# A change to a kernel

A Trainium2 kernel in Tile. Each change is traced through the code before it is run; then its result is given, and at the end why.

## The inputs

From the reference program:

~~~python
D_MODEL = 1024
BATCH = 1
SEQ = 1024
DEPTH = 1
CHUNK = 64
MIX_WIDTH = D_MODEL
ATTN_WIDTH = MIX_WIDTH // 2
N_HEADS = 8
HEAD_DIM = ATTN_WIDTH // N_HEADS
POOL_WIDTH = MIX_WIDTH - ATTN_WIDTH
POOL_WINDOWS = (2, 4, 8, 16)
N_POOL_GROUPS = len(POOL_WINDOWS)
POOL_GROUP = POOL_WIDTH // N_POOL_GROUPS
IN_WIDTH = 3 * ATTN_WIDTH + N_HEADS + POOL_WIDTH
D_FF = -(-(8 * D_MODEL) // (3 * 256)) * 256
Q_BLOCK = 128
EPS = 1e-6
kernel_name = "fox_pool_hybrid_block"
_drawn_inputs = setup_inputs
def setup_inputs(seed: int = 0) -> dict:
    key = jax.random.key(seed)
    ks = jax.random.split(key, 13)
    f32 = jnp.float32
    nrm = lambda k, shape, scale: jax.random.normal(k, shape, f32) * scale
    return {
        "x": jax.random.normal(ks[0], (BATCH, SEQ, D_MODEL), f32),
        "norm1_g": 1.0 + nrm(ks[1], (DEPTH, D_MODEL), 0.05),
        "w_in": nrm(ks[2], (DEPTH, D_MODEL, IN_WIDTH), D_MODEL ** -0.5),
        "b_forget": 2.0 + nrm(ks[3], (DEPTH, N_HEADS), 0.5),
        "w_pool": nrm(ks[4], (DEPTH, N_POOL_GROUPS, POOL_GROUP, POOL_GROUP), POOL_GROUP ** -0.5),
        "pool_scale": 1.0 + nrm(ks[5], (DEPTH, POOL_WIDTH), 0.1),
        "w_out": nrm(ks[6], (DEPTH, MIX_WIDTH, D_MODEL), MIX_WIDTH ** -0.5),
        "norm2_g": 1.0 + nrm(ks[7], (DEPTH, D_MODEL), 0.05),
        "w_gate": nrm(ks[8], (DEPTH, D_MODEL, D_FF), D_MODEL ** -0.5),
        "w_up": nrm(ks[9], (DEPTH, D_MODEL, D_FF), D_MODEL ** -0.5),
        "w_down": nrm(ks[10], (DEPTH, D_FF, D_MODEL), D_FF ** -0.5),
        "final_g": 1.0 + nrm(ks[11], (D_MODEL,), 0.05),
    }
def setup_inputs(seed=0):
    import zlib
    import numpy as np
    out = dict(_drawn_inputs(seed))
    spreads = {}
    factors = {}
    for name, (base, spread) in spreads.items():
        noise = np.random.default_rng([zlib.crc32(name.encode()), seed]).standard_normal(out[name].shape)
        drawn = base * np.exp(spread * noise) if base else spread * noise
        out[name] = __import__('jax').numpy.asarray(drawn.astype(out[name].dtype))
    for name, factor in factors.items():
        out[name] = (out[name] * factor).astype(out[name].dtype)
    return out
~~~

## The kernel

This version passes the check below. Parts that the changes do not touch are left out, as marked.

~~~python
from contextlib import ExitStack
import concourse.bass as bass
import concourse.tile as tile
from concourse import mybir
from concourse.masks import make_identity
from concourse._compat import with_exitstack
F32 = mybir.dt.float32
R = mybir.dt.float32r
AF = mybir.ActivationFunctionType
ALU = mybir.AluOpType
PSUM = bass.MemoryType.PSUM
DRAM = bass.MemoryType.DRAM
P = 128
S = 1024
D = 1024
NT = S // P
ND = D // P
H = 8
HD = 64
NPAIR = H // 2
AW = H * HD
F0 = 3 * AW
U0 = F0 + H
WINDOWS = (2, 4, 8, 16)
HALO = 16
D_FF = 2816
NF = D_FF // P
NG = NF // 2
EPS = 1e-6
BIG = 1e38
AUG = 4
VW = 4 * HD
def f32(ap):
    return ap.bitcast(F32)
# ... lines 35 to 51 left out
):
    nc = tc.nc
    xf, of = x[0], out[0]
    def pool(name, side="left", **kw):
        g = tc.tile_pool(name=name, bufs=1, side=side, reuse_waits="tile", **kw)
        return g
    const = ctx.enter_context(pool("const"))
    stat = ctx.enter_context(pool("stat", "right"))
    stat.tile([P, 24], F32, name="edge_right")
    ident = const.tile([P, P], F32, name="ident")
    wmask = const.tile([P, S], F32, name="wmask")
    dram = ctx.enter_context(tc.tile_pool(name="dram", bufs=1, space=DRAM))
# ... lines 64 to 66 left out
    def psum_pool(name):
        if ps_pool[0] is not None:
            ps_pool[0].__exit__(None, None, None)
        if name:
            ps_pool[0] = pool(name, space=PSUM)
            ps_pool[1] = ps_pool[0].__enter__()
    def bank(name, tag, bufs, n=1):
        shape = [P, 512] if n == 1 else [P, n, 512]
        return ps_pool[1].tile(shape, F32, tag=tag, bufs=bufs, name=name)
    neg_half = const.tile([P, 1], F32, name="neg_half")
    nc.vector.memset(neg_half, -0.5)
    first = const.tile([P, 1], F32, name="first")
# ... lines 79 to 90 left out
    rcount = const.tile([P, HALO], F32, name="rcount")
    for t in range(HALO):
        nc.gpsimd.memset(rcount[:, t : t + 1], 1.0 / (t + 1))
    pscale = const.tile([P, len(WINDOWS)], F32, name="pscale")
    const.tile([P, 56], F32, name="edge_left")
    mixd = dram.tile([ND, P, S], F32, name="mixd")
    augd = dram.tile([H, 2 * AUG, S], F32, name="augd")
    def split(hi, lo, src, eng=nc.vector):
        nc.scalar.activation(out=hi, in_=src, func=AF.Copy)
        return eng.tensor_tensor(out=lo, in0=src, in1=f32(hi), op=ALU.subtract)
    def inv_rms(pl, ss, name):
        ms = pl.tile([P, 1], F32, tag="ms", bufs=4, name=f"ms_{name}")
        nc.gpsimd.tensor_scalar(
            out=ms, in0=ss, scalar1=1.0 / D, scalar2=EPS, op0=ALU.mult, op1=ALU.add
        )
        rstd = pl.tile([P, 1], F32, tag="rstd", bufs=4, name=f"rstd_{name}")
        nc.gpsimd.tensor_tensor(out=rstd, in0=ms, in1=neg_half, op=ALU.pow)
        return rstd
    def rms_rows(pl, src, gb, dst, name, spare=False, junk=None):
        ss = pl.tile([P, 1], F32, tag="ss", bufs=4, name=f"ss_{name}")
        nc.scalar.activation(out=dst if junk is None else junk, in_=src, func=AF.Square, accum_out=ss)
        rstd = inv_rms(pl, ss, name)
        if spare:
            nc.scalar.activation(out=dst, in_=src, func=AF.Copy, scale=rstd)
            nc.gpsimd.tensor_tensor(out=dst, in0=dst, in1=gb, op=ALU.mult)
        else:
            return nc.vector.scalar_tensor_tensor(
                out=dst, in0=src, scalar=rstd, in1=gb, op0=ALU.mult, op1=ALU.mult
            )
# ... lines 120 to 132 left out
    mark = {}
    def mm3(ps, lh, ll, rh, rl, start, stop, read_open=False):
        kw = dict(skip_group_check=read_open)
        nc.tensor.matmul(ps, lh, rh, start=start, stop=False, **kw)
        nc.tensor.matmul(ps, lh, rl, start=False, stop=False, **kw)
        mark["mm"] = nc.tensor.matmul(ps, ll, rh, start=False, stop=stop, **kw)
    def wsplit(pl, src, name, tags=("wh", "wl"), nb=2, eng=nc.vector):
        wr = wpool.tile([P, 1024], F32, tag="wr", bufs=2, name=f"r_{name}")
        dst = wr if len(src.shape) == 2 else wr.rearrange("p (c e) -> p c e", e=src.shape[2])
        nc.sync.dma_start(out=dst, in_=src)
        if len(tags) == 1:
            both = pl.tile([P, 2, 1024], R, tag=tags[0], bufs=nb, name=f"hl_{name}")
            wh, wl = both[:, 0, :], both[:, 1, :]
        else:
            wh = pl.tile([P, 1024], R, tag=tags[0], bufs=nb, name=f"h_{name}")
            wl = pl.tile([P, 1024], R, tag=tags[1], bufs=nb, name=f"l_{name}")
        split(wh, wl, wr, eng)
        return wh, wl
    def page_tiles(to, name):
        pl, tags, nb = to[0], to[1] if len(to) > 1 else ("wh", "wl"), to[2] if len(to) > 2 else 2
        if len(tags) == 1:
            both = pl.tile([P, 2, 1024], R, tag=tags[0], bufs=nb, name=f"hl_{name}")
            return both[:, 0, :], both[:, 1, :]
        return tuple(pl.tile([P, 1024], R, tag=t, bufs=nb, name=f"{x}_{name}") for x, t in zip("hl", tags))
    def chunk(wt, e):
        return wt.rearrange("p (c e) -> p c e", e=e)
# ... lines 159 to 161 left out
    hTh = hpool.tile([P, ND, S], R, name="hTh")
    hTl = hpool.tile([P, ND, S], R, name="hTl")
    vpool = vpool_g.__enter__()
    vt = {}
    def vtile(p):
        vt[p] = vpool.tile([P, NT, 2, 2 * HD], R, tag=("va", "vb", "vc", "va")[p], bufs=1, name=f"v{p}")
    def vsplit(ps, tt, p0):
        for k in range(2):
            src = ps[:, k * P : (k + 1) * P].rearrange("p (h e) -> p h e", e=HD)
            vh = vt[p0 + k][:, tt, :, 0:HD]
            vl = vt[p0 + k][:, tt, :, HD : 2 * HD]
            nc.scalar.activation(out=vh, in_=src, func=AF.Copy)
            nc.vector.tensor_tensor(out=vl, in0=src, in1=f32(vh), op=ALU.subtract)
    psum_pool("ps_early")
    with pool("early", "right") as ep:
        xts = {}
        def e2(name, dt=F32):
            return ep.tile([P, HALO + S], dt, tag="e2", bufs=9, name=name)
        def xload(tt):
            xts[tt] = ep.tile([P, D], F32, tag="x", bufs=4, name=f"x{tt}") if tt < 4 else e2(f"x{tt}")[:, 0:D]
            nc.sync.dma_start(out=xts[tt], in_=xf[tt * P : (tt + 1) * P, :])
        VF = VW + H
        HC = ND // 2
        xload(0)
        gb = ep.tile([P, D], F32, name="g1b")
        nc.scalar.dma_start(out=gb, in_=norm1_g[0].partition_broadcast(P))
        wvr = ep.tile([P, ND, VW], F32, name="wvr")
        wfr = ep.tile([P, ND, H], F32, name="wfr")
        wvh = ep.tile([P, ND, VF], R, name="wvh")
        wvl = ep.tile([P, ND, VF], R, name="wvl")
# ... lines 192 to 196 left out
        for tt in range(1, NT):
            xload(tt)
        junk = ep.tile([P, D], mybir.dt.bfloat16, name="junk")
        bfb = ep.tile([P, 2 * H], F32, name="bfb")[:, 0:H]
# ... lines 201 to 207 left out
        fl = ep.tile([P, NT, H], F32, name="fl")
        copies = []
        def v_split(*quarters):
            for q in quarters:
                cs = slice(2 * q, 2 * q + 2)
                split(wvh[:, cs, 0:VW], wvl[:, cs, 0:VW], wvr[:, cs, :])
        for tt in range(NT):
# ... lines 215 to 224 left out
            if tt == 0:
                with tc.issue_after(copies[0].ins):
                    v_split(2, 3)
            ts = slice(tt * P, (tt + 1) * P)
            ps = bank(f"v01_{tt}", "s", 4)
            for c in range(ND):
# ... lines 231 to 233 left out
        def ft(name):
            return ep.tile([P, NT, H], F32, name=name)
        fa, fe, fz, fz2, fs, fm = (ft(n) for n in ("fa", "fe", "fz", "fz2", "fs", "fm"))
        nc.vector.tensor_scalar(out=fa, in0=fl, scalar1=-1.0, scalar2=None, op0=ALU.mult)
        nc.vector.tensor_tensor(out=fa, in0=fa, in1=fl, op=ALU.min)
        nc.scalar.activation(out=fe, in_=fa, func=AF.Exp)
        nc.vector.tensor_scalar(out=fz2, in0=fe, scalar1=2.0, scalar2=None, op0=ALU.add)
        nc.vector.reciprocal(out=fz2, in_=fz2)
        nc.vector.tensor_tensor(out=fz, in0=fe, in1=fz2, op=ALU.mult)
        nc.vector.tensor_tensor(out=fz2, in0=fz, in1=fz, op=ALU.mult)
        nc.vector.tensor_scalar(
            out=fs, in0=fz2, scalar1=1.0 / 17, scalar2=1.0 / 15, op0=ALU.mult, op1=ALU.add
        )
        for n in range(13, 0, -2):
            nc.vector.tensor_tensor(out=fs, in0=fs, in1=fz2, op=ALU.mult)
            nc.vector.tensor_scalar(out=fs, in0=fs, scalar1=1.0 / n, scalar2=None, op0=ALU.add)
        nc.vector.tensor_tensor(out=fs, in0=fs, in1=fz, op=ALU.mult)
        nc.vector.tensor_scalar(out=fm, in0=fl, scalar1=0.0, scalar2=None, op0=ALU.min)
        nc.vector.scalar_tensor_tensor(
            out=fs, in0=fs, scalar=-2.0, in1=fm, op0=ALU.mult, op1=ALU.add
        )
        def decay():
            lfT = []
            for a in range(2):
                lfT.append(bank(f"lf{a}", "t", 4))
                for tt in range(4):
                    nc.tensor.transpose(lfT[a][0:H, tt * P : (tt + 1) * P], fs[:, 4 * a + tt, :], ident)
            def row(name, dt=F32):
                return ep.tile([P, S], dt, tag="x", bufs=4, name=name)[0:H, :]
            one, cc = row("one"), row("cc")
            zero = wmask[0:H, 0:512]
            chl = [row("chi", R), row("clo", R)]
            nc.gpsimd.memset(one, 1.0)
            for a in range(2):
# ... lines 268 to 272 left out
            for n in range(2):
                chl.append(row(("nhi", "nlo")[n], R))
                nc.scalar.activation(out=chl[2 + n], in_=f32(chl[n]), func=AF.Copy, scale=-1.0)
            rows = [one, one, f32(chl[2]), f32(chl[3]), f32(chl[0]), f32(chl[1]), one, one]
            for n, row in enumerate(rows):
                (nc.sync if row is one else nc.gpsimd).dma_start(out=augd[:, n, :], in_=row)
        def mix(g):
            (ph, pl), (wph, wpl) = phl[g], wps[g]
            for tb in range(2):
                ts = slice(tb * 512, (tb + 1) * 512)
                ps = bank(f"m{g}_{tb}", *(("s", 4) if g > 1 else rotate("tp", 2)))
                mm3(ps, wph, wpl, ph[:, ts], pl[:, ts], True, True)
                if g > 1:
                    mo = e2(f"mo{g}_{tb}")[:, 0:512]
                else:
                    mo = ap_.tile([P, 512], F32, tag="th", bufs=3, name=f"mo{g}_{tb}")
                nc.scalar.activation(out=mo, in_=ps, func=AF.Copy, scale=pscale[:, g : g + 1])
                nc.sync.dma_start(out=mixd[NPAIR + g, :, ts], in_=mo)
        us, pfs, phl, wps = {}, {}, {}, {}
        def group_project(g, mid=None):
            wh, wl = wsplit(wpool, w_in_r[:, :, U0 + g * P : U0 + (g + 1) * P], f"u{g}", eng=nc.gpsimd)
            wh, wl = chunk(wh, P), chunk(wl, P)
            wpr = ep.tile([P, P], F32, tag="wpr", bufs=2, name=f"wpr{g}")
            nc.sync.dma_start(out=wpr, in_=w_pool[0, g])
            wpp, nb = (ep, 2) if g > 1 else (hpool, 2)
            wps[g] = [wpp.tile([P, P], R, tag=t, bufs=nb, name=f"{t}{g}") for t in ("wph", "wpl")]
# ... lines 299 to 301 left out
            for tb in range(2):
                ts = slice(tb * 512, (tb + 1) * 512)
                ps = bank(f"u{g}_{tb}", "s", 4)
                for c in range(ND):
                    mm3(ps, wh[:, c, :], wl[:, c, :], hTh[:, c, ts], hTl[:, c, ts], c == 0, c == ND - 1)
                nc.scalar.activation(out=u[:, HALO + tb * 512 : HALO + (tb + 1) * 512], in_=ps, func=AF.Copy)
                if mid and tb == 0:
                    mid()
        def group_pool(g, eng):
# ... lines 311 to 321 left out
            nc.vector.scalar_tensor_tensor(
                out=pf[:, HALO:S], in0=prev[:, 2 * HALO :], scalar=1.0 / w, in1=u[:, 2 * HALO :],
                op0=ALU.mult, op1=ALU.subtract,
            )
            nc.vector.tensor_tensor(
                out=pf[:, 0 : w - 1], in0=prev[:, HALO : HALO + w - 1], in1=rcount[:, 0 : w - 1], op=ALU.mult
            )
            nc.vector.tensor_scalar(
                out=pf[:, w - 1 : HALO], in0=prev[:, HALO + w - 1 : 2 * HALO], scalar1=1.0 / w, scalar2=None,
                op0=ALU.mult,
            )
            nc.vector.tensor_tensor(
                out=pf[:, 0:HALO], in0=pf[:, 0:HALO], in1=u[:, HALO : 2 * HALO], op=ALU.subtract
            )
        def group_split(g, tiles):
            phl[g] = [t[:, 0:S] for t in tiles]
            split(*phl[g], pfs[g][:, 0:S])
        def early_split(g):
            group_split(g, [e2(f"ph{g}", R), e2(f"pl{g}", R)])
        pf01 = vpool.tile([P, 2, S], F32, tag="vc", bufs=1, name="pf01")
# ... lines 342 to 346 left out
        early_split(3)
        group_project(0, lambda: mix(3))
        group_pool(1, nc.vector)
        early_split(2)
# ... lines 351 to 354 left out
    def rotate(tag, n):
        turns[tag] += 1
        return f"{tag}{turns[tag] % n}", 1
# ... lines 358 to 360 left out
    def stack(name, j):
        return ap_.tile([P, S], R, tag=f"st{j}", bufs=6, name=name)
    def project(p, between=None):
# ... lines 364 to 367 left out
        for kind in range(2):
# ... lines 369 to 372 left out
            if staged:
                lows = wpool.tile([P, 2, 512], R, tag="wr", bufs=2, name=f"lo{kind}_{p}")
# ... lines 375 to 382 left out
            for tb in range(2):
                ts = slice(tb * 512, (tb + 1) * 512)
                ps = bank(f"qk{kind}_{p}_{tb}", "m", 2)
                for c in range(ND):
# ... lines 387 to 389 left out
                hi = ap_.tile([P, 512], R, tag="hi", bufs=2, name=f"hi{kind}_{p}_{tb}")
                nc.scalar.activation(out=hi, in_=ps, func=AF.Copy, scale=sc)
                if staged:
                    nc.vector.scalar_tensor_tensor(
                        out=lows[:, tb, :], in0=ps, scalar=sc, in1=f32(hi), op0=ALU.mult, op1=ALU.subtract
                    )
                for j in range(2):
                    js = slice(j * HD, (j + 1) * HD)
                    upper, lower = one[j][HD : 2 * HD, ts], two[j][0:HD, ts]
                    nc.sync.dma_start(out=f32(one[j][0:HD, ts]), in_=f32(hi[js, :]))
# ... lines 400 to 403 left out
                    else:
                        nc.vector.scalar_tensor_tensor(
                            out=low, in0=ps[js, :], scalar=sc, in1=f32(hi[js, :]), op0=ALU.mult, op1=ALU.subtract
                        )
                yield
    def project_v23():
# ... lines 410 to 417 left out
        for tt in range(NT):
            ts = slice(tt * P, (tt + 1) * P)
            ps = bank(f"v23_{tt}", "m", 2)
            for c in range(ND):
# ... lines 422 to 431 left out
    def scores(h, i):
# ... lines 433 to 435 left out
        n = (i + 1) * P
        ts = slice(i * P, (i + 1) * P)
        pr = ap_.tile([P, (2 * (i // 2) + 2) * P], F32, tag=f"pr{i // 2}", bufs=2, name=f"p{h}_{i}")
        mn = 3e38
        for n0 in range(0, n, 512):
            n1 = min(n, n0 + 512)
            z = bank(f"z{h}_{i}_{n0}", *rotate("z", 3))[:, : n1 - n0]
            nc.tensor.matmul(z, q1[:, ts], k1[:, n0:n1], start=True, stop=False)
            nc.tensor.matmul(z, q2[0 : HD + AUG, ts], k2[0 : HD + AUG, n0:n1], start=False, stop=True)
            now = ap_.tile([P, 1], F32, tag="mn", bufs=8, name=f"mn{h}_{i}_{n0}")
            nc.vector.tensor_tensor_reduce(
                out=pr[:, n0:n1], in0=z, in1=wmask[:, S - n + n0 : S - n + n1], scale=1.0, scalar=mn,
                op0=ALU.add, op1=ALU.min, accum_out=now,
            )
            mn = now
        rs = ap_.tile([P, 1], F32, tag="rs", bufs=4, name=f"rs{h}_{i}")
        nc.scalar.activation(out=pr[:, :n], in_=pr[:, :n], func=AF.Exp, scale=-1.0, bias=mn, accum_out=rs)
        rr = ap_.tile([P, 1], F32, tag="rr", bufs=4, name=f"rr{h}_{i}")
        nc.vector.reciprocal(out=rr, in_=rs)
        nc.gpsimd.tensor_scalar(
            out=pr[:, :n], in0=pr[:, :n], scalar1=rr, scalar2=1.0, op0=ALU.mult, op1=ALU.mult
        )
        probs[h, i] = pr
    def turn(h, sb, pc):
# ... lines 460 to 462 left out
        for s in (2 * pc, 2 * pc + 1):
            first = 0 if s <= 2 * sb else 1
            spans.append((s, w, first))
            for a in range(first, 2):
                nc.tensor.transpose(tp[:, w : w + P], probs[h, 2 * sb + a][:, s * P : (s + 1) * P], ident)
                w += P
        th = ap_.tile([P, 512], R, tag="th", bufs=3, name=f"th{h}_{sb}_{pc}")
        tl = ap_.tile([P, 512], R, tag="tl", bufs=3, name=f"tl{h}_{sb}_{pc}")
        nc.scalar.activation(out=th[:, :w], in_=tp[:, :w], func=AF.Copy)
        nc.vector.tensor_tensor(out=tl[:, :w], in0=tp[:, :w], in1=f32(th[:, :w]), op=ALU.subtract)
        return spans, th, tl
    def values(h, sb, po, piece):
        p, j = divmod(h, 2)
        spans, th, tl = piece
        for s, o, first in spans:
            wd = (2 - first) * P
            for part in (th, tl):
                mark["pv"] = nc.tensor.matmul(
                    po[:, first * P : 2 * P], vt[p][:, s, j, :], part[:, o : o + wd],
                    start=(s == 0 and part is th), stop=(s == 2 * sb + 1 and part is tl),
                )
    def combine(h, sb, po):
        p, j = divmod(h, 2)
        mine = slice(j * HD, (j + 1) * HD)
        other = slice((1 - j) * HD, (2 - j) * HD)
        tmp = ap_.tile([P, 256], F32, tag="tmp", bufs=2, name=f"tmp{h}_{sb}")
        at = ap_.tile([P, 256], F32, tag="at", bufs=2, name=f"at{h}_{sb}")
        nc.scalar.activation(out=tmp[mine, :], in_=po[other, 0:256], func=AF.Copy)
        nc.vector.tensor_tensor(out=at[mine, :], in0=po[mine, 0:256], in1=tmp[mine, :], op=ALU.add)
        nc.sync.dma_start(out=mixd[p, mine, sb * 256 : (sb + 1) * 256], in_=at[mine, :])
    NSB = NT // 2
    jobs = [(h, sb) for h in range(H) for sb in range(NSB)]
    AHEAD = {0: [], 1: [], 2: [], 3: []}
    def job_steps(n):
# ... lines 497 to 505 left out
        held = []
        def tr(pc):
            held.append(turn(h, sb, pc))
        def pv(pc):
            values(h, sb, po, held[pc])
        t_steps = [[lambda pc=pc: tr(pc)] for pc in range(sb + 1)]
        for pc in range(sb + 1):
            if pc + 1 <= sb:
                t_steps[pc + 1].append(lambda pc=pc: pv(pc))
            else:
                t_steps.append([lambda pc=pc: pv(pc), lambda: combine(h, sb, po)])
        z_steps = [[lambda t=t: scores(*t)] for t in nxt]
        while t_steps or z_steps:
            if t_steps:
# ... lines 520 to 524 left out
    LOOK = 1
    begun = set()
    def attend(p, fill, counts, drain=True):
# ... lines 528 to 533 left out
        for n in range(2 * NSB):
            steps = job_steps(2 * NSB * p + n)
            quota = counts[n]
            given = 0
            for k, step in enumerate(steps):
                for f in step:
                    f()
                want = quota * (k + 1) // len(steps)
                while given < want and next(fill, StopIteration) is not StopIteration:
                    given += 1
        if drain:
            for _ in fill:
                pass
    for n, _ in enumerate(project(0)):
        if n in (1, 9):
            g = 1 if n == 1 else 0
# ... lines 550 to 552 left out
    def both(*gens):
        for g in gens:
            yield from g
    attend(0, project(1), [5, 4, 4, 3, 8, 6, 6, 0])
    attend(1, both(project(2), project_v23()), [10, 7, 6, 8, 10, 8, 12, 0])
    W, VB, VC = (wpool,), (vpool, ("vb",), 1), (vpool, ("vc",), 1)
    ST0, ST1 = (ap_, ("st0", "st0"), 6), (ap_, ("st1", "st1"), 6)
    raw_pages = {}
    def raw_page(kind, c, pl, tag):
        t = raw_pages[kind, c] = pl.tile([P, 1024], F32, tag=tag, bufs=2, name=f"r_{kind}{c}")
        nc.sync.dma_start(out=t, in_=mixd[c] if kind == "mix" else w_out[0, c * P : (c + 1) * P, :])
    def split_page(kind, c, to, eng):
        pages = page_tiles(to, f"{kind}{c}")
        split(*pages, raw_pages.pop((kind, c)), eng)
        return pages
    ahead = {}
    def first_chunk():
        for kind, to in (("mix", VB), ("wo", W)):
            raw_page(kind, NPAIR, wpool, "wr")
            ahead[kind] = [split_page(kind, NPAIR, to, nc.gpsimd)]
        raw_page("mix", NPAIR + 1, wpool, "wr")
    attend(2, project(3, first_chunk), [5, 2, 1, 6, 14, 7, 7, 1])
    hpool_g.__exit__(None, None, None)
    ORDER = (0, 4, 1, 5, 2, 3, 6, 7)
    xw = ctx.enter_context(pool("xw"))
    XW = (("r1", 2), ("r0", 2), ("s1", 1), ("s2", 1), ("s3", 1), ("s4", 1))
    def xw_tile(tag, name, shape=None):
        return xw.tile(list(shape or (P, dict(XW)[tag], 1024)), F32, tag=tag, bufs=1, name=name)
    def xw_rows(order, name):
        rows, left = {}, list(order)
        for tag, n in XW:
            t = xw_tile(tag, f"{name}_{tag}")
            for k in range(n):
                rows[left.pop(0)] = t[:, k, :]
        return rows
    x2 = xw_rows([tt for a in range(NT // 2) for tt in (a, a + NT // 2)], "x2")
    junk2 = xw.tile([P, D], mybir.dt.bfloat16, name="junk2")
    x2d = [dram.tile([P, D], F32, name=f"x2d{tt}") for tt in range(NT)]
    def x2_load(tt):
        nc.sync.dma_start(out=x2[tt], in_=xf[tt * P : (tt + 1) * P, :])
    op_g = pool("outp")
    op = op_g.__enter__()
    row_banks = [("m", 2)]
    row_count = [0]
    def rows2(lhs, rhs, tt, name):
        ts = slice(tt * P, (tt + 1) * P)
        for hf in range(2):
            hs = slice(hf * 512, (hf + 1) * 512)
            ps = bank(f"{name}_{tt}_{hf}", *row_banks[row_count[0] % len(row_banks)])
            row_count[0] += 1
            for n, ((lh, ll), (rh, rl)) in enumerate(zip(lhs, rhs)):
                mm3(ps, lh[:, ts], ll[:, ts], rh[:, hs], rl[:, hs], n == 0, n == len(lhs) - 1)
            nc.vector.tensor_tensor(out=x2[tt][:, hs], in0=ps, in1=x2[tt][:, hs], op=ALU.add)
            yield
    M, O = (op, ("mh", "ml")), (op, ("oh", "ol"))
    last = {}
    def first_rows():
# ... lines 610 to 615 left out
        for kind, c, tag in (("wo", 6, "oh"), ("mix", 6, "ml"), ("wo", 7, "mh"), ("mix", 7, "ol")):
            raw_page(kind, c, op, tag)
        later = [
            ("wo", 6, VC, nc.vector), ("mix", 6, ST0, nc.gpsimd), ("wo", 7, W, nc.vector),
            ("mix", 7, ST1, nc.gpsimd), ("wo", 0, ST0, nc.vector), ("mix", 0, VB, nc.gpsimd),
        ]
        for n, tt in enumerate(ORDER):
            if n + 2 < NT:
                x2_load(ORDER[n + 2])
            if n == 2:
                raw_page("wo", 0, wpool, "wr")
                raw_page("mix", 0, wpool, "wr")
            yield from rows2(lhs, rhs, tt, "o4")
            if n < len(later):
                kind, c, to, eng = later[n]
                second[kind].append(split_page(kind, c, to, eng))
    second = dict(mix=[], wo=[])
    def second_rows():
        for k, (kind, c, to) in enumerate(
            (("wo", 1, O), ("mix", 1, M), ("wo", 2, O), ("mix", 2, M), ("wo", 3, W))
        ):
            raw_page(kind, c, wpool, "wr")
            last.setdefault(dict(wo="rhs", mix="lhs")[kind], []).append(split_page(kind, c, to, nc.gpsimd))
        for tt in ORDER:
            yield from rows2(second["mix"], second["wo"], tt, "o6")
    fill = both(first_rows(), second_rows())
    attend(3, fill, [3, 3, 4, 4, 4, 4, 3, 2], drain=False)
    def page(tag, name):
        return [wpool.tile([P, 1024], R, tag=t, bufs=2, name=f"{name}_{x}") for t, x in zip(tag, "hl")]
    def mix_halves(c):
        raw = vpool.tile([P, 2, 1024], F32, tag="va", bufs=1, name=f"r_mix{c}")[:, 0, :]
        hi, lo = page(("wr", "wr"), f"mix{c}")
        halves = [slice(a * 512, (a + 1) * 512) for a in range(2)]
        for hs in halves:
            nc.sync.dma_start(out=raw[:, hs], in_=mixd[c][:, hs])
        for hs in halves:
            split(hi[:, hs], lo[:, hs], raw[:, hs])
        return hi, lo
    last["lhs"].append(mix_halves(3))
    gb2 = wmask
    nc.sync.dma_start(out=gb2, in_=norm2_g[0].partition_broadcast(P))
    def last_row(tt):
        for hf, _ in enumerate(rows2(last["lhs"], last["rhs"], tt, "o2")):
            hs = slice(hf * 512, (hf + 1) * 512)
            mark["store", tt, hf] = nc.sync.dma_start(out=x2d[tt][:, hs], in_=x2[tt][:, hs])
    def norm2(tt):
        return rms_rows(stat, x2[tt], gb2, x2[tt], f"b{tt}", junk=junk2)
    with tc.issue_after(mark["pv"].ins):
        for _ in fill:
            pass
    last_row(ORDER[0])
    norm2(ORDER[0])
    late_g.__exit__(None, None, None)
    blk_g = pool("blk", "right")
    blk = blk_g.__enter__()
    KEYS = ("b11", "b21", "t2", "t3", "t1", "b22", "t4")
    IN_V = dict(b22h="va", t4h="vb", t4l="vc")
    def blk_tile(key, shape, dt, name):
        pl, tag = (vpool, IN_V[key]) if key in IN_V else (blk, key)
        return pl.tile(shape, dt, tag=tag, bufs=1, name=name)
    wgu = [w[0].rearrange("(c p) f -> p c f", p=P) for w in (w_gate, w_up)]
    BANKS = dict(zip([(c, n) for c in ("c1", "c2", "c3") for n in range(2)], ("z0", "z1", "z2", "tp0", "tp1", "po")))
    tbank = {}
    TURNS = dict(zip(ORDER, ("c3", "c2", "c1", "c3", "c1", "c2", "c3")))
    def turn2(tt):
        for a in range(2):
            at = (BANKS[TURNS[tt], a], 1) if tt != ORDER[-1] else ("m", 2)
            z = tbank[tt, a] = bank(f"tr{a}_b{tt}", *at)
            for c in range(4):
                d0 = (4 * a + c) * P
                mark["turn", tt] = nc.tensor.transpose(z[:, c * P : (c + 1) * P], x2[tt][:, d0 : d0 + P], ident)
    def place(key, a, src, eng):
        ts = slice(a * P, (a + 1) * P)
        hi, lo = (t[:, :, ts] for t in blocks[key])
        return split(hi, lo, src.rearrange("p (c t) -> p c t", t=P), eng)
    def upper_blocks(a):
        place("b11", a, tbank[a, 0], nc.vector)
        place("b21", a, tbank[a, 1], nc.vector)
        for n in range(2):
            nc.scalar.activation(out=x2[a][:, n * 512 : (n + 1) * 512], in_=tbank[a, n], func=AF.Copy)
    def lower_steps(b):
        a = b - NT // 2
        b12, b22 = tbank[b, 0], tbank[b, 1]
        t1, t4 = x2[a][:, 0:512], x2[a][:, 512:D]
        t2, t3 = x2[b][:, 0:512], x2[b][:, 512:D]
        late_row = b in ORDER[-2:]
        def sub(out, in0, in1):
            return lambda: nc.vector.tensor_tensor(out=out, in0=in0, in1=in1, op=ALU.subtract)
        def copied():
            nc.scalar.activation(out=t3, in_=b12, func=AF.Copy)
            return sub(t3, b22, t3)()
        def block(key, src, eng):
            return lambda: place(key, a, src, eng)
        return dict(
            t1=sub(t1, b12, t1), t2=sub(t2, b22, t1), t3=copied, t4=sub(t4, t4, t2),
            T1=block("t1", t1, nc.gpsimd), T2=block("t2", t2, nc.vector if late_row else nc.gpsimd),
            T3=block("t3", t3, nc.gpsimd), T4=block("t4", t4, nc.gpsimd), B=block("b22", b22, nc.vector),
        )
    def lower_blocks(b):
        steps = lower_steps(b)
        for k in ("t1", "t2", "T2", "T1", "t3", "B", "T3", "t4", "T4"):
            steps[k]()
    def turned_blocks(tt):
        (upper_blocks if tt < NT // 2 else lower_blocks)(tt)
    FIRST = ("P1", "P2", "P6", "P5", "P7", "P3", "P4")
    PRODUCTS = ("P1", "P2", "P6", "P7", "P5", "P3", "P4")
    BLOCK = dict(P1="b11", P2="b21", P6="t2", P7="t3", P5="t1", P3="b22", P4="t4")
    BANK = dict(P1="c1", P6="c1", P5="c1", P3="c1", P2="c2", P7="c3", P4="c3")
    FRESH = ("P1", "P2", "P7")
    CLOSING = ("P2", "P3", "P4")
    pages = {}
    count = [0]
    banks = {}
    def gu_page(name, src, raw=None):
        n = count[0]
        count[0] += 1
        hi, lo = page((("wh", "wl"), ("wh", "wl"), ("wr", "wr"))[n % 3], name)
        h2, l2 = (t.rearrange("p (g e) -> p g e", g=2) for t in (hi, lo))
        if raw:
            r = vpool.tile([P, 2, 1024], F32, tag=raw, bufs=1, name=f"r_{name}")[:, :, 0:512]
# ... lines 736 to 738 left out
        if isinstance(src, list):
            for g in range(2):
                mark["page"] = split(h2[:, g, :], l2[:, g, :], src[g])
        else:
            mark["page"] = split(h2, l2, src, nc.gpsimd if raw else nc.vector)
        return hi, lo
    def product(j, k, n, cs=range(ND // 2)):
        if k in FRESH and 0 in cs:
            banks[BANK[k], n] = bank(f"gu{j}_{k}{n}", BANKS[BANK[k], n], 1)
        ps = banks[BANK[k], n]
        bh, bl = blocks[BLOCK[k]]
        wh, wl = pages[j, k]
        for c in cs:
            ws = slice(n * 512 + c * P, n * 512 + (c + 1) * P)
            mm3(
                ps, wh[:, ws], wl[:, ws], bh[:, c, :], bl[:, c, :],
                k in FRESH and c == 0, k in CLOSING and c == ND // 2 - 1, True,
            )
# ... lines 757 to 760 left out
    def gu_raw(j, f, halves=(0, 1)):
        if 0 in halves:
            raws[j, f] = xw_tile(f"r{f if j else 1 - f}", f"r{f}_{j}")
        f0 = (2 * j + f) * P
        cs = slice(halves[0] * 4, halves[-1] * 4 + 4)
        for n in range(2):
            dst = raws[j, f][:, n, :].rearrange("p (c e) -> p c e", e=P)
            nc.sync.dma_start(out=dst[:, cs, :], in_=wgu[n][:, cs, f0 : f0 + P])
    for n, tt in enumerate(ORDER):
        if n:
            last_row(tt)
            if n < NT - 1:
                norm2(tt)
                turn2(ORDER[n - 1])
                turned_blocks(ORDER[n - 1])
    for a in range(2):
        with tc.issue_after(mark["store", ORDER[4 + a], 1].ins):
            gu_raw(0, 0, (a,))
    gu_raw(0, 1)
    op_g.__exit__(None, None, None)
    with tc.issue_after(mark["mm"].ins):
        product(0, "P1", 0)
    turn2(ORDER[-2])
    with tc.issue_after(mark["turn", ORDER[-2]].ins):
        product(0, "P1", 1)
    work_g = pool("work")
    wk = work_g.__enter__()
    hsd = {(k, j): dram.tile([P, 512], F32, name=f"hsd{k}_{j}") for k in PRODUCTS for j in range(NG)}
    def wk_tile(tag, bufs, name):
        return wk.tile([P, 512], F32, tag=tag, bufs=bufs, name=name)
    def gu_parts(j):
        r0, r1 = raws[j, 0], raws[j, 1]
        return r0[:, :, 0:512], r0[:, :, 512:1024], r1[:, :, 0:512], r1[:, :, 512:1024]
    def gu_sums(j):
        a11, a12, a21, a22 = gu_parts(j)
        s1, s2, s3, s4 = (xw_tile(f"s{i}", f"s{i}_{j}", (P, 2, 512)) for i in (1, 2, 3, 4))
        g = nc.gpsimd.tensor_tensor
        g(out=s1, in0=a21, in1=a22, op=ALU.add)
        g(out=s2, in0=s1, in1=a11, op=ALU.subtract)
        g(out=s3, in0=a11, in1=a21, op=ALU.subtract)
        g(out=s4, in0=a12, in1=s2, op=ALU.subtract)
        return dict(P1=a11, P2=a12, P6=s2, P7=s3, P5=s1, P3=s4, P4=a22)
    a11, a12, a21, a22 = gu_parts(0)
    s1, s2 = ([wk_tile("h", 10, f"s{i}_0{n}") for n in range(2)] for i in (1, 2))
    operands = {0: dict(P1=a11, P2=a12, P6=s2, P5=s1, P4=a22)}
    def first_page(k):
        pages[0, k] = gu_page(f"gu0_{k}", operands[0][k])
        return mark["page"]
    def sum1(n):
        return nc.vector.tensor_tensor(out=s1[n], in0=a21[:, n, :], in1=a22[:, n, :], op=ALU.add)
    def sum2(n):
        return nc.vector.tensor_tensor(out=s2[n], in0=s1[n], in1=a11[:, n, :], op=ALU.subtract)
    def sum3():
        s3 = operands[0]["P7"] = xw_tile("s1", "s3_0", (P, 2, 512))
        return nc.vector.tensor_tensor(out=s3, in0=a11, in1=a21, op=ALU.subtract)
    def sum4(n):
        if n == 0:
            operands[0]["P3"] = xw_tile("s2", "s4_0", (P, 2, 512))
        return nc.vector.tensor_tensor(
            out=operands[0]["P3"][:, n, :], in0=a12[:, n, :], in1=s2[n], op=ALU.subtract
        )
    def step(tt, k):
        return lambda: lower_steps(tt)[k]()
    b6, b7 = ORDER[-2:]
    order = [
        lambda: first_page("P2"), step(b6, "t1"), step(b6, "t2"), lambda: norm2(b7),
        lambda: sum1(0), lambda: sum1(1), step(b6, "T1"), lambda: turn2(b7), step(b7, "t1"), step(b7, "t2"),
        lambda: sum2(0), lambda: sum2(1), step(b6, "T2"), lambda: first_page("P6"), step(b7, "T2"), step(b7, "T1"),
        step(b6, "t3"), step(b6, "B"), step(b6, "T3"), step(b7, "t3"), step(b7, "B"), step(b7, "T3"),
        step(b6, "t4"), step(b7, "t4"), step(b6, "T4"), step(b7, "T4"),
        lambda: first_page("P5"), sum3,
    ]
    at = None
    for do in order:
        with tc.issue_after(at.ins) if at else ExitStack():
            ins = do()
        if ins is not None and ins.ins.engine == mybir.EngineType.DVE:
            at = ins
    with tc.issue_after(at.ins):
        sum4(0)
        sum4(1)
    snaps = {}
    def snap(j, key, n):
        t = snaps[j, key, n] = wk_tile("su" if key == "sU2" else "sp", 2, f"sn{j}_{key}{n}")
        nc.scalar.activation(out=t, in_=banks["c1", n], func=AF.Copy)
    spills = []
    feats = {}
    def feature(j, name, key):
        t = feats[name] = wk_tile("h", 10, f"{name}_{j}")
        if key:
            spills.append((hsd[key, j], t))
        return t
    def corner(j, name, key, src, to):
        h = feature(j, name, to)
        q = wk_tile("q", 2, f"q{name}_{j}")
        if key is None:
            nc.scalar.activation(out=q, in_=banks[src, 0], func=AF.Silu)
            nc.vector.tensor_tensor(out=h, in0=banks[src, 1], in1=q, op=ALU.mult)
        else:
            nc.vector.tensor_tensor(out=q, in0=banks[src, 0], in1=snaps.pop((j, key, 0)), op=ALU.add)
            nc.scalar.activation(out=q, in_=q, func=AF.Silu)
            nc.vector.tensor_tensor(out=h, in0=banks[src, 1], in1=snaps.pop((j, key, 1)), op=ALU.add)
            nc.gpsimd.tensor_tensor(out=h, in0=h, in1=q, op=ALU.mult)
    def feature_sum(j, name, key, a, b, op):
        t = feature(j, name, key)
        eng = nc.gpsimd if j + 1 < NG else nc.vector
        eng.tensor_tensor(out=t, in0=feats[a], in1=feats[b], op=op)
    def spill(q=nc.scalar):
        while spills:
            d, h = spills.pop(0)
            q.dma_start(out=d, in_=h)
    def h22_from(j):
        return "P5" if j else "P7"
    def after(j, k):
        if k in ("P1", "P6", "P5"):
            for n in range(2):
                snap(j, dict(P1="sP1", P6="sU2", P5="sU4")[k], n)
        if k == "P2":
            with tc.issue_after(mark["page"].ins) if j == 0 else ExitStack():
                corner(j, "h11", "sP1", "c2", "P1")
        if k == h22_from(j):
            corner(j, "h22", "sU4", "c3", "P4")
        if k == "P3":
            corner(j, "h12", None, "c1", None)
            feature_sum(j, "f1", "P5", "h12", "h22", ALU.add)
            feature_sum(j, "f2", "P6", "f1", "h11", ALU.subtract)
            feature_sum(j, "f3", "P7", "h11", "h12", ALU.subtract)
        if k == "P4":
            corner(j, "h21", "sU2", "c3", "P2")
            feature_sum(j, "f4", "P3", "h21", "f2", ALU.subtract)
    todo = [(j, k) for j in range(NG) for k in (PRODUCTS if j else FIRST)]
    for i, (j, k) in enumerate(todo):
        if i + 2 < len(todo):
            j2, k2 = todo[i + 2]
            if (j2, k2) not in pages:
                pages[j2, k2] = gu_page(f"gu{j2}_{k2}", operands[j2][k2])
            if k2 == "P3" and j2 + 1 < NG:
                gu_raw(j2 + 1, 0)
            if k2 == "P4" and j2 + 1 < NG:
                gu_raw(j2 + 1, 1)
                operands[j2 + 1] = gu_sums(j2 + 1)
        if i:
            spill()
            if i == 1:
                product(j, k, 0, (0, 1))
                with tc.issue_after(mark["turn", ORDER[-1]].ins):
                    product(j, k, 0, (2, 3))
                    product(j, k, 1)
# ... lines 909 to 915 left out
    GROUPS = ((0, 1), (2, 3, 4), (5, 6, 7), (8, 9, 10))
    ORDER2 = ("P1", "P2", "P6", "P7", "P5", "P4", "P3")
    BANK1 = ("z2", "tp0", "z0", "z1")
    BANK3 = (("m", 2), ("m", 2), ("tp1", 1), ("po", 1))
    PAGES = (("t3h", "t3l", "t1h", "t1l"), ("b22h", "b22l", "t4h", "t4l"))
    SUMS = dict(P5="b21h", P6="b21l", P7="t2h", P4="t2l")
# ... lines 922 to 924 left out
    def down_raw(b, par):
        g = GROUPS[b]
        if b == 0:
            t = blk_tile(("b11h", "b11l")[par], [P, len(g), D], F32, f"r_wd{par}_{b}")
        else:
            t = late["p"].tile([P, len(g), D], F32, tag=f"wd{par}", bufs=1, name=f"r_wd{par}_{b}")
        for i, j in enumerate(g):
            f = 2 * j + par
            nc.sync.dma_start(out=t[:, i, :], in_=w_down[0, f * P : (f + 1) * P, :])
        moving[b, ("P1", "P2")[par]] = t[:, :, 0:512]
        moving[b, ("b12", "P3")[par]] = t[:, :, 512:D]
    def down_sum(b, k):
        a0, a1 = dict(P5=("b12", "P1"), P6=("P3", "P5"), P7=("P3", "b12"), P4=("P2", "P6"))[k]
        t = blk_tile(SUMS[k], [P, len(GROUPS[b]), 512], F32, f"sum{k}_{b}")
        eng = nc.gpsimd if b == 0 or (b, k) == (1, "P5") else nc.vector
        eng.tensor_tensor(out=t, in0=moving[b, a0], in1=moving[b, a1], op=ALU.subtract)
        moving[b, k] = t
    def down_load(i):
        b, k = steps2[i]
        n = len(GROUPS[b])
        if b == 0:
            r = wpool.tile([P, n, 512], F32, tag="wr", bufs=2, name=f"r_f{i}")
        else:
            r = blk_tile(("b11l", "b11h")[i % 2], [P, n, 512], F32, f"r_f{i}")
        for m, j in enumerate(GROUPS[b]):
            nc.sync.dma_start(out=r[:, m, :], in_=hsd[k, j])
        raw2[i] = r
    def down_page(i):
        b, k = steps2[i]
        n = len(GROUPS[b])
        fh, fl, wh, wl = (blk_tile(t, [P, n, 512], R, f"d{i}_{m}") for m, t in enumerate(PAGES[i % 2]))
        split(wh, wl, moving[b, k])
        split(fh, fl, raw2.pop(i))
        stationary[i] = fh, fl, wh, wl
# ... lines 959 to 962 left out
    down_page(1)
    for k in ("P5", "P6", "P7", "P4"):
        down_sum(0, k)
    x2 = xw_rows(range(NT), "x2f")
    for tt in range(NT):
        nc.sync.dma_start(out=x2[tt], in_=x2d[tt])
    spill(nc.gpsimd)
    work_g.__exit__(None, None, None)
    late_p = pool("late")
    late["p"] = late_p.__enter__()
    rstds = {}
    halves = [slice(a * 512, (a + 1) * 512) for a in range(2)]
    early = {}
    def sides(tt):
        return halves if tt < NT // 2 else halves[::-1]
    def final_early(tt):
        e = sides(tt)[0]
        part = early[tt] = late["p"].tile([P, 16], F32, name=f"sse{tt}")[:, 0:1]
        nc.scalar.activation(out=junk2[:, e], in_=x2[tt][:, e], func=AF.Square, accum_out=part)
        nc.gpsimd.tensor_scalar(out=part, in0=part, scalar1=D * EPS, scalar2=None, op0=ALU.add)
        nc.gpsimd.tensor_tensor(out=x2[tt][:, e], in0=x2[tt][:, e], in1=gfb[:, e], op=ALU.mult)
    def final_rms(tt):
        l = sides(tt)[1]
        ss = stat.tile([P, 1], F32, tag="ss", bufs=4, name=f"ss_c{tt}")
        nc.scalar.activation(out=junk2[:, l], in_=x2[tt][:, l], func=AF.Square, accum_out=ss)
        ms = stat.tile([P, 1], F32, tag="ms", bufs=4, name=f"ms_c{tt}")
        nc.gpsimd.tensor_scalar(
            out=ms, in0=ss, scalar1=early[tt], scalar2=1.0 / D, op0=ALU.add, op1=ALU.mult
        )
        rstds[tt] = stat.tile([P, 1], F32, tag="rstd", bufs=4, name=f"rstd_c{tt}")
        nc.gpsimd.tensor_tensor(out=rstds[tt], in0=ms, in1=neg_half, op=ALU.pow)
    def final(tt):
        rstd, row, rows = rstds[tt], x2[tt], of[tt * P : (tt + 1) * P, :]
        e, l = sides(tt)
        nc.vector.scalar_tensor_tensor(
            out=row[:, l], in0=row[:, l], scalar=rstd, in1=gfb[:, l], op0=ALU.mult, op1=ALU.mult
        )
        nc.sync.dma_start(out=rows[:, l], in_=row[:, l])
        nc.scalar.activation(out=row[:, e], in_=row[:, e], func=AF.Copy, scale=rstd)
        (nc.scalar if tt == NT // 2 - 1 else nc.sync).dma_start(out=rows[:, e], in_=row[:, e])
    ADDS = dict(P1=(0, 0), P2=(0, 0), P6=(1, 0), P7=(1, 1), P5=(1, 1), P4=(1, 0), P3=(0, 1))
    finished = []
    held = {}
    for i, (b, k) in enumerate(steps2):
        g = GROUPS[b]
        last_group = b == len(GROUPS) - 1
        more = b + 1 < len(GROUPS)
        if b and k in ("P1", "P2", "P6"):
            with tc.issue_after(added.ins):
                down_sum(b, dict(P1="P6", P2="P7", P6="P4")[k])
        if 0 < i < len(steps2) - 1:
            down_page(i + 1)
        if i + 2 < len(steps2):
            down_load(i + 2)
        if k == "P6" and more:
            down_raw(b + 1, 0)
        if k == "P4" and more:
            down_sum(b + 1, "P5")
            down_raw(b + 1, 1)
        fh, fl, wh, wl = stationary.pop(i)
        for c in range(NT // 2):
            ts = slice(c * P, (c + 1) * P)
            kind = 1 if k in ("P1", "P6", "P5", "P3") else 3
            if k in ("P1", "P2", "P7"):
                held[kind, c] = bank(f"d{i}_{c}", *((BANK1[c], 1) if kind == 1 else BANK3[c]))
            ps = held[kind, c]
            for m in range(len(g)):
                mm3(
                    ps, fh[:, m, ts], fl[:, m, ts], wh[:, m, :], wl[:, m, :],
                    k in ("P1", "P2", "P7") and m == 0, k in ("P2", "P4", "P3") and m == len(g) - 1, True,
                )
            down, right = ADDS[k]
            row = x2[c + down * NT // 2][:, halves[right]]
            added = nc.vector.tensor_tensor(out=row, in0=ps, in1=row, op=ALU.add)
            if last_group and k in ("P6", "P5"):
                final_early(c + right * NT // 2)
            if last_group and k in ("P4", "P3"):
# ... lines 1040 to 1049 left out
_INS = [
# ... lines 1051 to 1053 left out
_OUTS = [((1, S, D), "float32")]
def kernel(**inputs):
# ... lines 1056 to 1062 left out
    for name in _INS:
        a = _np.ascontiguousarray(inputs[name])
        arrays[f"in_{name}_dram"] = a
        args.append(
            nc.dram_tensor(f"in_{name}_dram", a.shape, _mybir.dt.from_np(a.dtype), kind="ExternalInput").ap()
        )
    for i, (shape, dtype) in enumerate(_OUTS):
        dt = _mybir.dt.from_np(_np.dtype(dtype))
        args.append(nc.dram_tensor(f"out_{i}_dram", shape, dt, kind="ExternalOutput").ap())
# ... lines 1072 to 1076 left out
~~~

## The check

Each version is built for the chip and then run in the instruction-level simulator with its race detector on. The run must end, and the outputs must be finite and agree with the reference within bounds. A version can fail by a data race, a semaphore race, a deadlock, NaN or inf, wrong values, a read of memory that it has not written, or a refusal by the build. The simulator fills memory that was never written with NaN and refuses most reads of bytes that still belong to an earlier tile. Tile gives a tile its slot at its first write; tiles of one tag take their slots in the order in which the code first writes them, while other ready work may be reordered; a deadlock over slots is found when the kernel is built.

## Change 1, to the kernel above

~~~diff
--- before.py
+++ after.py
@@ -658,8 +658,20 @@
         for hf, _ in enumerate(rows2(last["lhs"], last["rhs"], tt, "o2")):
             hs = slice(hf * 512, (hf + 1) * 512)
             mark["store", tt, hf] = nc.sync.dma_start(out=x2d[tt][:, hs], in_=x2[tt][:, hs])
+    normed = {}
     def norm2(tt):
         return rms_rows(stat, x2[tt], gb2, x2[tt], f"b{tt}", junk=junk2)
+    def norm2_aside(tt):
+        ss = stat.tile([P, 1], F32, tag="ss", bufs=4, name=f"ss_b{tt}")
+        nc.scalar.activation(out=junk2, in_=x2[tt], func=AF.Square, accum_out=ss)
+        rstd = inv_rms(stat, ss, f"b{tt}")
+        normed[tt] = [wk_tile("h", 10, f"nx{tt}_{a}") for a in range(2)]
+        for a, t in enumerate(normed[tt]):
+            hs = slice(a * 512, (a + 1) * 512)
+            ins = nc.vector.scalar_tensor_tensor(
+                out=t, in0=x2[tt][:, hs], scalar=rstd, in1=gb2[:, hs], op0=ALU.mult, op1=ALU.mult
+            )
+        return ins
     with tc.issue_after(mark["pv"].ins):
         for _ in fill:
             pass
@@ -681,9 +693,10 @@
         for a in range(2):
             at = (BANKS[TURNS[tt], a], 1) if tt != ORDER[-1] else ("m", 2)
             z = tbank[tt, a] = bank(f"tr{a}_b{tt}", *at)
+            row = normed[tt][a] if tt in normed else x2[tt][:, a * 512 : (a + 1) * 512]
             for c in range(4):
-                d0 = (4 * a + c) * P
-                mark["turn", tt] = nc.tensor.transpose(z[:, c * P : (c + 1) * P], x2[tt][:, d0 : d0 + P], ident)
+                cs = slice(c * P, (c + 1) * P)
+                mark["turn", tt] = nc.tensor.transpose(z[:, cs], row[:, cs], ident)
     def place(key, a, src, eng):
         ts = slice(a * P, (a + 1) * P)
         hi, lo = (t[:, :, ts] for t in blocks[key])
@@ -823,12 +836,12 @@
         return lambda: lower_steps(tt)[k]()
     b6, b7 = ORDER[-2:]
     order = [
-        lambda: first_page("P2"), step(b6, "t1"), step(b6, "t2"), lambda: norm2(b7),
+        lambda: first_page("P2"), step(b6, "t1"), step(b6, "t2"), lambda: norm2_aside(b7),
         lambda: sum1(0), lambda: sum1(1), step(b6, "T1"), lambda: turn2(b7), step(b7, "t1"), step(b7, "t2"),
-        lambda: sum2(0), lambda: sum2(1), step(b6, "T2"), lambda: first_page("P6"), step(b7, "T2"), step(b7, "T1"),
-        step(b6, "t3"), step(b6, "B"), step(b6, "T3"), step(b7, "t3"), step(b7, "B"), step(b7, "T3"),
+        lambda: sum2(0), lambda: sum2(1), step(b6, "T2"), lambda: first_page("P6"), step(b7, "T2"),
+        lambda: first_page("P5"), step(b7, "T1"),
+        step(b6, "t3"), step(b6, "B"), step(b6, "T3"), step(b7, "t3"), step(b7, "B"), step(b7, "T3"), sum3,
         step(b6, "t4"), step(b7, "t4"), step(b6, "T4"), step(b7, "T4"),
-        lambda: first_page("P5"), sum3,
     ]
     at = None
     for do in order:
~~~

### Trace

1. The diff, hunk by hunk.
 - Hunk 1 adds the dict `normed` and `norm2_aside(tt)`. It touches `stat` tags "ss", "ms", "rstd", the `junk2` tile, two tiles of `wk` tag "h" (10 slots), and reads `x2[tt]` and `gb2`.
 - Hunk 2 makes `turn2` read `normed[tt][a]` where present, else a 512-column half of `x2[tt]`. The PSUM banks stay the same.
 - Hunk 3 uses `norm2_aside(b7)` in `order`. It also moves `first_page("P5")` ahead of `step(b7, "T1")`, and moves `sum3` ahead of the four t4/T4 steps. It touches `wpool` pages, `xw` tag "s1", and the chain through `at`.

2. Names in `norm2_aside`. `wk_tile` and `wk` are bound further down the function. Is the call made before they exist? The only call sits in a lambda of `order`, run by `for do in order:`, after `wk = work_g.__enter__()` and `def wk_tile`. `norm2` is called in the ORDER loop only for n = 1..6 (`if n < NT - 1`), so `ss_b7` and `rstd_b7` each appear once.

3. Operands of the new instructions. The Square writes bf16 `junk2` with an fp32 accumulator, as `rms_rows` did. Each `scalar_tensor_tensor` has two SBUF inputs [128,512] starting at partition 0, a [P,1] scalar in SBUF and an SBUF output [P,512]. The start quadrants agree, so the Trainium skill's hang rule for two-input Vector instructions is not touched. a = 0 covers columns 0..511 and a = 1 covers 512..1023, so both tiles are fully written.

4. `turn2` indices. For row 6 (`b6`, not in `normed`), a = 1, c = 3: the row is `x2[6][:, 512:1024]` and `cs` is 384..511, so columns 896..1023; the old `d0` was 7*128 = 896. For row 7, a = 0, c = 0 reads `nx7_0[:, 0:128]`. `normed[7]` is filled by the fourth item of `order` and `turn2(b7)` is the eighth, so the values are written first. The index arithmetic is unchanged.

5. Row 7 now stays un-normalised in `x2[7]`. Does a later step want the normalised row there? `lower_steps(7)` has t2 = `x2[7][:, 0:512]`, written by `sub(t2, b22, t1)`, and t3 = `x2[7][:, 512:D]`, written by `activation(out=t3, in_=b12)` before it is read. Both halves are overwritten before any read, and b12, b22 come from PSUM. The reads by the norm and by the store to `x2d[7]` come earlier, and Tile orders overwrites of a tracked tile behind them.

6. Tag "h", 10 slots. First writes in code order: nx7_0, nx7_1, s1_00, s1_01, s2_00, s2_01 make 6. Then for j = 0 come h11, h22, h12, f1, making 10. f2 is the 11th and can take the slot of nx7_0, whose last readers are the four transposes of `turn2(b7)`, long before. f3 can take that of nx7_1. h21 can take that of s1_00, last read by the P5 page and by sum2. f4 can take that of s1_01, also done. No feature tile precedes its slot's last reader, so this tag does not block.

7. `first_page("P5")` moved. Its operand is the list `s1`, written by sum1(0) and sum1(1), which stand earlier. `count` is consumed in the order P2, P6, P5 before and after, so the tag choice by n % 3 does not shift. Does the page wait on something behind it on the chain? If P1 is n = 0 (the call for it is in left-out lines, and part of `gu_page` is also left out), P5 is n = 3 and takes wh/wl from P1's page. That page is read by `product(0, "P1", 0)` and `product(0, "P1", 1)`. They are issued behind `mark["mm"]` and the transposes of row 6, and they write z0 and z1. Row 2 held those banks and `turned_blocks(2)` released them in the loop. Neither product needs a later item of `order`. `mark["page"]` is still the P5 split when `after(0, "P2")` uses it.

8. `sum3` moved. The tile it writes first:
 `s3 = operands[0]["P7"] = xw_tile("s1", "s3_0", (P, 2, 512))`, with `bufs=1` in `xw_tile`.
 Who holds tag "s1" of `xw` at that time? `x2 = xw_rows([tt for a in range(NT // 2) for tt in (a, a + NT // 2)], "x2")` gives the row order 0, 4, 1, 5, 2, 6, 3, 7. XW hands them out as r1: 0, 4; r0: 1, 5; s1: 2; s2: 6; s3: 3; s4: 7. The only slot of "s1" therefore holds row 2, and s3_0 of 2*512*4 = 4096 bytes takes the same slot.

9. Is row 2 finished at the new place of `sum3`? For `step(b6, ...)`, b6 = ORDER[-2] = 6, so a = 6 - 4 = 2, and
 `t1, t4 = x2[a][:, 0:512], x2[a][:, 512:D]`.
 t1 and T1 of b6 come earlier. But `step(b6, "t4")`, the `sub(t4, t4, t2)`, reads and writes `x2[2][:, 512:D]`, and `step(b6, "T4")` splits that same half on ScalarE and GpSimd. Both now stand after `sum3`; before the change `sum3` was the last item, after both T4 steps. So row 2 has two accessors still to come when s3_0 wants its slot.

10. Could the scheduler simply run t4 and T4 of b6 first and then `sum3`? The release of the row 2 tile depends on all its accessors, so `sum3` must wait for t4(b6) and T4(b6). The loop, however, does
 `with tc.issue_after(at.ins) if at else ExitStack():` and then `at = ins` for each DVE result.
 `sum3` returns a `nc.vector.tensor_tensor`, so `at` becomes `sum3`. The next item is `step(b6, "t4")`, also `nc.vector`, so it gets an edge that puts it behind `sum3` on VectorE. The loop closes: sum3 -> slot s1 -> release of row 2 -> t4(b6) -> edge to sum3. No other slot exists and no schedule avoids it.

11. Does the other moved allocation share this? `sum4` takes "s2" (row 6) and still runs after the loop, where t2, t3, T2, T3 of b6 are done. P5 allocates nothing in `xw`. Only `sum3` is caught.

12. Weighing. The norm moved aside, the transposes, the "h" ring and the P5 page all hold on the printed lines. The early `sum3` is a certain circular wait on every schedule. It is met while slots are assigned at build time, before any value is computed, so neither stale bytes nor wrong values can appear first. The forecast is a deadlock over the single "s1" slot of `xw`, between `sum3` and `step(b6, "t4")`.

Verdict before the run: it deadlocks (chance of passing: 3 in 100).

### Result

The version deadlocked.

~~~text
DeadlockException: Deadlock detected!
Tile r_wd0_0_7862 (needed by I-7863, InstDMACopy from kernel.py::946) is waiting for a slot of tag 'b11h' of pool 'blk' (bufs=1); all of that tag's slots are held by b11h_4462.
Tile r_wd1_0_7868 (needed by I-7869, InstDMACopy from kernel.py::946) is waiting for a slot of tag 'b11l' of pool 'blk' (bufs=1); all of that tag's slots are held by b11l_4463.
Tile r1_1_5112 (needed by I-5113, InstDMACopy from kernel.py::781) is waiting for a slot of tag 'r1' of pool 'xw' (bufs=1); all of that tag's slots are held by r0_0_4800.
Tile r0_1_5077 (needed by I-5078, InstDMACopy from kernel.py::781) is waiting for a slot of tag 'r0' of pool 'xw' (bufs=1); all of that tag's slots are held by r1_0_4805.
Tile s3_0_4993 (needed by I-4994, InstTensorTensor from kernel.py::828) is waiting for a slot of tag 's1' of pool 'xw' (bufs=1); all of that tag's slots are held by x2_s1_3514.
If the tiles on a line above must be live at the same time, raise bufs= for their tag or give some of them another tag.
  line 1085, in kernel: with _tile.TileContext(nc, schedule_with_timeline_sim=True) as tc:
~~~

## Trying a fix

Steps 8 to 10 found it: `s3_0` (line 828) waits for `s1`, held by `x2_s1`, row 2, while `t4` of `b6` queues behind `sum3`. The `r0`, `r1`, `b11h` and `b11l` waits follow. The repair must put `sum3` after `T4` of `b6`.

~~~diff
--- before.py
+++ after.py
@@ -841,6 +841,6 @@
         lambda: sum2(0), lambda: sum2(1), step(b6, "T2"), lambda: first_page("P6"), step(b7, "T2"),
         lambda: first_page("P5"), step(b7, "T1"),
-        step(b6, "t3"), step(b6, "B"), step(b6, "T3"), step(b7, "t3"), step(b7, "B"), step(b7, "T3"), sum3,
-        step(b6, "t4"), step(b7, "t4"), step(b6, "T4"), step(b7, "T4"),
+        step(b6, "t3"), step(b6, "B"), step(b6, "T3"), step(b7, "t3"), step(b7, "B"), step(b7, "T3"),
+        step(b6, "t4"), step(b7, "t4"), step(b6, "T4"), step(b7, "T4"), sum3,
     ]
     at = None
~~~

With `sum3` last, `t4` and `T4` of `b6` no longer wait behind it, so row 2 can leave `s1`. The early P5 page and the normalised row stay. Tag `h` keeps 10 slots; the two added tiles are last read by the transposes of row 7. No byte is added. The main risk is a second wait around the early P5 page, likely none, since the P1 products that free its slots need only earlier rows. Chance of passing: 91 in 100.

The patched version passed the check.

The pass confirms that moving `sum3` behind both T4 steps ends the circular wait; the patched version was not run on a chip. It cures the fault and gives up only the early `sum3`; the aside norm and early P5 page stay, neither tested alone. "The repair must put `sum3` after `T4` of `b6`" is too strong. The loop's edge reaches only VectorE instructions and `T4` runs on ScalarE and GpSimd, so by the printed code it is enough that `sum3` stands after `t4` of `b6`. A new tag for `s3_0` would also drop the claim on `s1`, if there is room for it; `s2`, `s3` and `s4` would not do at the early place, because `t4` of `b6` or of `b7` still uses the rows that they hold. The place between `t4` and `T4` of `b6` was not tried. That P1's page frees P5's slots guessed at left-out lines.

## Why change 1 failed

The deciding rule, in the code and the check's own terms, is that a one-slot tag is freed only after every accessor of its holder; an order edge may not put one of those accessors behind the instruction that wants the slot. `xw_tile` sets `bufs=1`, and the loop over `order` adds the edge. Before the change the same allocation stood last in `order`, after both T4 steps.

On a chip. The build stops while the instructions are being ordered, so no program exists and nothing reaches a chip.

The trace in hindsight. Steps 8 to 10 decided it and hold: the slot's holder, its remaining users, then the `at` edge. Step 9's two accessors are steps of the list: `T4` issues two instructions, so three instructions are still to come. The message confirms step 8's holder and the blocked `sum3`. It does not print the edge of step 10, which rests on the printed loop; the pass after moving `sum3` alone agrees with it.

Step 7 rested partly on left-out lines for P1 being page 0 and for `gu_page`. The patched version keeps the norm aside and the earlier P5 page, so for the check neither brings a fault in that order.

To carry over. When an item moves earlier in a list chained by `issue_after`, and it first writes a tile of a one-slot tag, find the tile holding that slot and check that no remaining user of it has to wait for the moved item, either by its own edge or through an instruction that it depends on.
